# A change to a kernel

A Trainium2 kernel in Tile. Each change is traced through the code before it is run; then its result is given, and at the end why.

## The inputs

From the reference program:

~~~python
D_MODEL = 1024
BATCH = 1
SEQ = 512
DEPTH = 1
GRID_W = 64
CTX_LEN = 256
N_HEADS = 8
N_KV_HEADS = 2
HEAD_DIM = 128
ROPE_THETA = 10000.0
Q_BLOCK = 128
CONV_DIM = 512
CONV_WIDTH = 31
FFN_DIM = 2816
FFN_CONV_WIDTH = 3
EPS = 1e-6
Q_DIM = N_HEADS * HEAD_DIM
KV_DIM = N_KV_HEADS * HEAD_DIM
IN_DIM = Q_DIM + 2 * KV_DIM + 2 * CONV_DIM + 2 * D_MODEL
SPLITS = (Q_DIM, Q_DIM + KV_DIM, Q_DIM + 2 * KV_DIM, Q_DIM + 2 * KV_DIM + 2 * CONV_DIM)
kernel_name = 'hybrid_gqa_conformer_convglu_dit_block'
_drawn_inputs = setup_inputs
def setup_inputs(seed: int = 0) -> dict:
    key = jax.random.key(seed)
    ks = jax.random.split(key, 24)
    def nrm(k, shape, scale):
        return jax.random.normal(k, shape, jnp.float32) * scale
    return {
        'x': nrm(ks[0], (BATCH, SEQ, D_MODEL), 1.0),
        'c': nrm(ks[1], (BATCH, D_MODEL), 1.0),
        'ctx': nrm(ks[2], (BATCH, CTX_LEN, D_MODEL), 1.0),
        'c_ctx': nrm(ks[3], (D_MODEL,), 1.0),
        'w_mod': nrm(ks[4], (DEPTH, D_MODEL, 6 * D_MODEL), 0.5 * D_MODEL ** -0.5),
        'b_mod': nrm(ks[5], (DEPTH, 6 * D_MODEL), 0.02),
        'norm1_g': 1.0 + nrm(ks[6], (DEPTH, D_MODEL), 0.02),
        'w_in': nrm(ks[7], (DEPTH, D_MODEL, IN_DIM), D_MODEL ** -0.5),
        'q_norm_g': 1.0 + nrm(ks[8], (DEPTH, HEAD_DIM), 0.02),
        'k_norm_g': 1.0 + nrm(ks[9], (DEPTH, HEAD_DIM), 0.02),
        'w_attn_out': nrm(ks[10], (DEPTH, Q_DIM, D_MODEL), Q_DIM ** -0.5),
        'conv_dw_w': nrm(ks[11], (DEPTH, CONV_WIDTH, CONV_DIM), CONV_WIDTH ** -0.5),
        'conv_dw_b': nrm(ks[12], (DEPTH, CONV_DIM), 0.02),
        'conv_ln_g': 1.0 + nrm(ks[13], (DEPTH, CONV_DIM), 0.02),
        'conv_ln_b': nrm(ks[14], (DEPTH, CONV_DIM), 0.02),
        'w_conv_out': nrm(ks[15], (DEPTH, CONV_DIM, D_MODEL), CONV_DIM ** -0.5),
        'w_out': nrm(ks[16], (DEPTH, D_MODEL, D_MODEL), D_MODEL ** -0.5),
        'norm2_g': 1.0 + nrm(ks[17], (DEPTH, D_MODEL), 0.02),
        'w_up': nrm(ks[18], (DEPTH, D_MODEL, 2 * FFN_DIM), D_MODEL ** -0.5),
        'ffn_dw_w': nrm(ks[19], (DEPTH, FFN_CONV_WIDTH, FFN_DIM), FFN_CONV_WIDTH ** -0.5),
        'ffn_dw_b': nrm(ks[20], (DEPTH, FFN_DIM), 0.02),
        'w_down': nrm(ks[21], (DEPTH, FFN_DIM, D_MODEL), FFN_DIM ** -0.5),
        'final_g': 1.0 + nrm(ks[22], (D_MODEL,), 0.02),
    }
def setup_inputs(seed=0):
    import zlib
    import numpy as np
    out = dict(_drawn_inputs(seed))
    spreads = {}
    factors = {'ctx': 8.0,
     'c_ctx': 3.155,
     'b_mod': 2.851,
     'norm1_g': 8.0,
     'q_norm_g': 8.0,
     'k_norm_g': 8.0,
     'conv_dw_b': 22.758,
     'conv_ln_g': 34.018,
     'conv_ln_b': 35.22,
     'norm2_g': 8.0,
     'ffn_dw_b': 23.725,
     'final_g': 8.132}
    for name, (base, spread) in spreads.items():
        noise = np.random.default_rng([zlib.crc32(name.encode()), seed]).standard_normal(out[name].shape)
        drawn = base * np.exp(spread * noise) if base else spread * noise
        out[name] = __import__('jax').numpy.asarray(drawn.astype(out[name].dtype))
    for name, factor in factors.items():
        out[name] = (out[name] * factor).astype(out[name].dtype)
    return out
~~~

## The kernel

This version passes the check below.

~~~python
from contextlib import ExitStack, contextmanager
import numpy as np
import concourse.bass as bass
import concourse.tile as tile
from concourse import mybir
from concourse.masks import make_identity
F32 = mybir.dt.float32
F32R = mybir.dt.float32r
AF = mybir.ActivationFunctionType
ALU = mybir.AluOpType
AX = mybir.AxisListType
P = 128
D = 1024
KT = D // P
T = 512
TT = T // P
CTX = 256
NH = 8
HD = 128
CONV = 512
CT = CONV // P
TAPS = 31
FFN = 2816
FT = FFN // P
EPS = 1e-6
GRID_W = 64
THETA = 10000.0
CH = 2048
GROUPS = ((0, 11), (11, 7), (18, 4))
CB = 2 * 512 + 32
FIRST = "m0 x0 r0 m1 w0 a0 r1 m2 w1 r2 a1 b0 m3 r3 a2 b1 a3 b2 b3"
WHOLE = (("sh1", 0), ("sc1", 0), ("sc1", 1))
Q_ORDER = "quqqq|uusfufsfsfsf"
KV_LAG, Q_LAG = 3, 3
KV_TAPS = (3, 4, 4, 3, 3, 2, 2, 1, 3, 2, 0, 2, 0, 0, 1, 1, 2, 1, 0, 0)
HEAD_TAPS = (0, 0, 0, 1, 1, 1, 1, 0)
GATE_TAPS = (6, 8, 4)
EARLY, AHEAD = 48, 6
HEAD_FILL = (2, 4, 5, 4, 5, 4, 4, 4)
PV_FIRST = (3, 4, 5)
LN_AT = (3, 4, 6)
MOD_IN = (0, 5, 6, 9, 11, 11)
MOD_OUT = (1, 6, 7, 10, 12, 12)
V_C, V_CC, V_BMOD, V_N1, V_N2 = 0, 8, 16, 64, 72
V_CW, V_CB, V_LG, V_LB = 80, 204, 208, 212
V_FW, V_FB = 216, 282
NV = 304
def cols(w, lo, hi):
    k = w.shape[0] // P
    return w[:, lo:hi].reshape(k, P, hi - lo).transpose(1, 0, 2).reshape(P, -1)
def krows(w, k0, k1, lo, hi):
    return cols(w[k0 * P : k1 * P], lo, hi)
def layout(inp):
    f = lambda n: np.asarray(inp[n])
    w_mod = f("w_mod")[0]
    w_in = f("w_in")[0]
    perm = np.concatenate([np.arange(0, HD, 2), np.arange(1, HD, 2)])
    nqk = (NH + 2) * HD
    qk = w_in[:, :nqk].reshape(D, NH + 2, HD)[:, :, perm].reshape(D, nqk)
    chunks, at = [], {}
    def put(name, a):
        at[name] = len(chunks)
        if a.shape[1] < CH:
            a = np.concatenate([a, np.zeros((P, CH - a.shape[1]), a.dtype)], 1)
        chunks.append(a)
    two = lambda p, q: np.concatenate([p, q], 1)
    w_up, w_dn = f("w_up")[0], f("w_down")[0]
    w_ao, w_co, w_o = f("w_attn_out")[0], f("w_conv_out")[0], f("w_out")[0]
    for j in range(4):
        put(("sc1", j), cols(w_mod, D + 256 * j, D + 256 * j + 256))
        put(("sh1", j), cols(w_mod, 256 * j, 256 * j + 256))
    for name, o in (("g1", 2 * D), ("sh2", 3 * D), ("sc2", 4 * D), ("g2", 5 * D)):
        for j in range(4):
            put((name, j), krows(w_mod, 4 * (j % 2), 4 * (j % 2) + 4, o + 512 * (j // 2), o + 512 * (j // 2) + 512))
    u0, g0 = 1536, 2560
    blk = lambda w, o, i, n=P: cols(w, o + n * i, o + n * i + n)
    for i in range(CT):
        put(("u", i), two(blk(w_in, u0 + CONV, i), blk(w_in, u0, i)))
    kv = np.concatenate([qk[:, D:], w_in[:, 1280:1536]], 1)
    for h in range(2):
        put(("kv", h), krows(kv, 4 * h, 4 * h + 4, 0, 512))
        put(("q0", h), krows(qk, 4 * h, 4 * h + 4, 0, 512))
        put(("q1", h), krows(qk, 4 * h, 4 * h + 4, 512, 1024))
    for j in range(0, 4, 2):
        put(("ga", j // 2), two(blk(w_in, g0, j), blk(w_in, g0, j + 1)))
        put(("ya", j // 2), two(blk(w_ao, 0, j), blk(w_ao, 0, j + 1)))
    for j in range(4, KT):
        put(("gy", j), two(blk(w_in, g0, j), blk(w_ao, 0, j)))
    gb = [blk(w_in, g0 + D, j) for j in range(KT)]
    yb = [blk(w_co, 0, j) for j in range(KT)]
    for j in range(2):
        put(("gz", j), two(gb[2 * j], gb[2 * j + 1]))
    for j in range(4, KT):
        put(("gz", j - 2), two(gb[j], yb[j - 4]))
    for j in range(4, KT, 2):
        put(("gz", 4 + j // 2), two(yb[j], yb[j + 1]))
    for j in range(2):
        for h in range(2):
            put(("wo", j, h), krows(w_o, 4 * h, 4 * h + 4, 512 * j, 512 * j + 512))
    for i in range(FT):
        put(("f", i), two(blk(w_up, 0, i), blk(w_up, FFN, i)))
    for f0, nf in GROUPS:
        for j in range(2):
            for k in range(f0, f0 + nf, 4):
                put(("wd", k, j), krows(w_dn, k, min(k + 4, f0 + nf), 512 * j, 512 * j + 512))
    wts = np.stack(chunks)
    vc = lambda a: a.reshape(-1, P).T
    cw = f("conv_dw_w")[0].reshape(TAPS, CT, P).transpose(2, 1, 0).reshape(P, CT * TAPS)
    fw = f("ffn_dw_w")[0].reshape(3, FT, P).transpose(2, 1, 0).reshape(P, FT * 3)
    vecs = np.concatenate(
        [
            vc(f("c")[0]), vc(f("c_ctx")), vc(f("b_mod")[0]), vc(f("norm1_g")[0]),
            vc(f("norm2_g")[0]), cw, vc(f("conv_dw_b")[0]), vc(f("conv_ln_g")[0]),
            vc(f("conv_ln_b")[0]), fw, vc(f("ffn_dw_b")[0]),
        ],
        1,
    )
    rows = np.concatenate(
        [f("q_norm_g")[0][perm], f("k_norm_g")[0][perm], f("b_mod")[0][2 * D : 3 * D],
         f("b_mod")[0][5 * D :], f("final_g")]
    )[None, :]
    half = HD // 2
    inv = np.float32(THETA) ** (-np.arange(0, half, 2, dtype=np.float32) / np.float32(half))
    r = np.repeat(np.arange(T // GRID_W, dtype=np.float32), GRID_W)
    col = np.tile(np.arange(GRID_W, dtype=np.float32), T // GRID_W)
    ang = np.concatenate([r[:, None] * inv, col[:, None] * inv], -1).astype(np.float32)
    cs = np.stack([np.cos(ang), np.sin(ang)]).astype(np.float32)
    rope = cs.reshape(2, TT, P, half).transpose(2, 0, 1, 3).reshape(P, 2 * TT * half)
    arrays = {
        "x": f("x")[0], "ctx": f("ctx")[0], "wts": wts, "vecs": vecs, "rows": rows,
        "rope": rope,
    }
    return {k: np.ascontiguousarray(v) for k, v in arrays.items()}, at
def body(tc, x_d, ctx_d, wts_d, vecs_d, rows_d, rope_d, out_d, at):
    nc = tc.nc
    es = ExitStack()
    V, S, G, PE = nc.vector, nc.scalar, nc.gpsimd, nc.tensor
    def pool(name, bufs=1, stack=es, **kw):
        return stack.enter_context(tc.tile_pool(name=name, bufs=bufs, reuse_waits="tile", **kw))
    def psum(name, stack):
        return pool(name, 1, stack, space=bass.MemoryType.PSUM)
    hlp = pool("hlp")
    cst = pool("cst")
    wp = pool("wp")
    slot = [cst.tile([P, 2, T], F32R, name=f"s{i}") for i in range(19)]
    cbuf = [cst.tile([P, CB], F32, name=f"cb{i}") for i in range(CT)]
    def split(src, hi, lo):
        a = S.copy(hi, src)
        b = V.tensor_tensor(lo, src, hi.bitcast(F32), ALU.subtract)
        return a.ins, b.ins
    def fetch(name, n=CH):
        raw = wp.tile([P, CH], F32, tag="raw", name="raw", bufs=3)
        nc.sync.dma_start(raw[:, :n], wts_d[at[name], :, :n])
        return raw
    done = []
    def weights(name, w, n=CH):
        raw = fetch(name, n)
        out = []
        for o in range(0, n, 1024):
            m = min(1024, n - o)
            t = hlp.tile([P, 2, 1024], F32R, tag="hl", name="hl", bufs=4)
            done[:] = split(raw[:, o : o + m], t[:, 0, :m], t[:, 1, :m])
            out.append(t[:, :, :m].rearrange("p a (k c) -> p a k c", c=w))
        return out
    def mm3(out, l, r, start, stop):
        l, r = (a if isinstance(a, tuple) else (a[:, 0], a[:, 1]) for a in (l, r))
        PE.matmul(out, lhsT=l[0], rhs=r[0], start=start, stop=False)
        PE.matmul(out, lhsT=l[0], rhs=r[1], start=False, stop=False)
        PE.matmul(out, lhsT=l[1], rhs=r[0], start=False, stop=stop)
    def mm_k(o, w, src, n=KT):
        for k in range(n):
            mm3(o, w[:, :, k], src[k], k == 0, k == n - 1)
    tok = lambda t, n=P: slice(t * P, t * P + n)
    flat = lambda t: t.rearrange("p a b -> p (a b)")
    vecs = cst.tile([P, NV], F32, name="vecs")
    nc.sync.dma_start(vecs, vecs_d)
    ident = cst.tile([P, P], F32, name="ident")
    make_identity(nc, ident)
    ones = cst.tile([P, P], F32, name="ones")
    G.memset(ones, 1.0)
    mhalf = cst.tile([P, 4], F32, name="mhalf")
    G.memset(mhalf, -0.5)
    vcol = lambda o, n=1: vecs[:, o : o + n]
    gq = cst.tile([P, 2, HD], F32, name="gq")
    def rsqrt(dst, ss, n, f=1.0):
        V.tensor_scalar(dst, ss, f / n, f * EPS, ALU.mult, ALU.add)
        G.tensor_tensor(dst, dst, mhalf[:, : dst.shape[1]], ALU.pow)
    cs = cst.tile([P, KT, 2], F32, name="cs")
    th = cst.tile([P, 16], F32, name="th")
    S.activation(th, vcol(V_C, 16), AF.Tanh, scale=0.5)
    V.scalar_tensor_tensor(th, th, 1.0, vcol(V_C, 16), ALU.add, ALU.mult)
    V.tensor_scalar(cs, th.rearrange("p (c k) -> p k c", c=2), 0.5, None, ALU.mult)
    bs = cst.tile([P, 16], F32, name="bs")
    V.tensor_scalar(bs[:, 0:8], vcol(V_BMOD + 8, 8), 1.0, None, ALU.add)
    V.tensor_scalar(bs[:, 8:16], vcol(V_BMOD + 32, 8), 1.0, None, ALU.add)
    cwh = vcol(V_CW, CT * TAPS)
    V.tensor_scalar(cwh, cwh, 0.5, None, ALU.mult)
    A1, B1, A1c, B1c, A2, B2 = (cst.tile([P, 8], F32, name=f"m{i}") for i in range(6))
    def small(n, tag):
        return cst.tile([P, n], F32, tag=tag, name=tag, bufs=4)
    def gemv_steps(part, r, k0, c):
        for k in range(r.shape[1]):
            s = cs[:, k0 + k, c : c + 1]
            if k0 + k == 0:
                yield V.tensor_scalar(part, r[:, k], s, None, ALU.mult)
            else:
                yield V.scalar_tensor_tensor(part, r[:, k], s, part, ALU.mult, ALU.add)
    def gemv(*a):
        for _ in gemv_steps(*a):
            pass
    def new_part():
        return cst.tile([P, 512], F32, tag="part", name="part", bufs=2)
    def to_cols(pt, part, n):
        for h in range(n):
            PE.matmul(pt[:, h : h + 1], lhsT=part[:, tok(h)], rhs=ones[:, 0:1], start=True, stop=True)
    def half_row(name, jj):
        part = new_part()
        for h in range(2):
            raw = fetch((name, 2 * jj + h))
            gemv(part, raw.rearrange("p (k c) -> p k c", c=512), 4 * h, 0)
        return part
    sixths = (("g1", 0), ("g1", 1), ("sc2", 0), ("sc2", 1), ("sh2", 0), ("sh2", 1))
    parts = {}
    def mod2(i):
        parts[i] = half_row(*sixths[i])
    def mod2_steps(i):
        n, jj = sixths[i]
        raw = [fetch((n, 2 * jj + h)) for h in range(2)]
        for _ in range(AHEAD):
            yield None
        parts[i] = new_part()
        for h in range(2):
            yield from gemv_steps(parts[i], raw[h].rearrange("p (k c) -> p k c", c=512), 4 * h, 0)
    def gate_row(pt, dst, part, j, f):
        PE.matmul(pt, lhsT=ones, rhs=part, start=True, stop=True)
        d = dst[:, 512 * j : 512 * j + 512]
        V.tensor_tensor(d, pt, d, ALU.add)
        if f != 1.0:
            V.tensor_scalar(d, d, f, None, ALU.mult)
    def normed(xt, xn, junk):
        ss, rs = small(1, "ss"), small(1, "rs")
        S.activation(junk, xt, AF.Square, accum_out=ss)
        rsqrt(rs, ss, D)
        V.tensor_scalar(xn, xt, rs, None, ALU.mult)
    pP = ExitStack()
    hx = slot[0:8]
    kx = slot[8:10]
    kc = [slot[10][:, :, g * CTX : (g + 1) * CTX] for g in range(2)]
    hc = [slot[11 + k // 2][:, :, (k % 2) * CTX : (k % 2) * CTX + CTX] for k in range(KT)]
    qT = slot[15:19] + slot[11:15]
    vs = [(cst.tile([P, HD], F32R, name=f"va{s}"), cst.tile([P, HD], F32, name=f"vb{s}")) for s in range(6)]
    yp = pool("yp")
    y4 = lambda shape, dt=F32: yp.tile(shape, dt, tag="y", name="y", bufs=2)
    p0s = ExitStack()
    ps = psum("ps0", p0s)
    acc = lambda: ps.tile([P, 512], F32, tag="acc", name="acc", bufs=2)
    trp = lambda: ps.tile([P, 512], F32, tag="tr", name="tr", bufs=2)
    bank = lambda: ps.tile([P, 512], F32, tag="bank", name="bank", bufs=4)
    pA = ExitStack()
    tp = pool("tp", stack=pA)
    tmp = lambda: tp.tile([P, T], F32, tag="tmp", name="tmp", bufs=3)
    TABq = tp.tile([P, 2, TT, HD], F32, tag="tabq", name="tabq", bufs=1)
    mark = [None]
    def heads(a):
        return a.rearrange("p (h c) -> p h c", c=HD)
    def head_scale(src, n, f, rs, junk):
        ss = small(4, "ssq")
        for h in range(n):
            S.activation(junk[:, tok(h)], src[:, tok(h)], AF.Square, accum_out=ss[:, h : h + 1])
        rsqrt(rs, ss[:, :n], HD, f)
    def roped(src, n, t, tab, out, b):
        a, b, src = heads(out), heads(b), heads(src)
        V.tensor_tensor(a[:, :n], src[:, :n], tab[:, 0, t : t + 1, :].broadcast_to([P, n, HD]), ALU.mult)
        V.tensor_tensor(b[:, :n], src[:, :n], tab[:, 1, t : t + 1, :].broadcast_to([P, n, HD]), ALU.mult)
        V.tensor_tensor(a[:, :n, 0:64], a[:, :n, 0:64], b[:, :n, 64:128], ALU.subtract)
        mark[0] = V.tensor_tensor(a[:, :n, 64:128], a[:, :n, 64:128], b[:, :n, 0:64], ALU.add).ins
        return a
    qs = cst.tile([P, 2, TT, 4], F32, name="qs")
    def q_norm(src, c, t, out):
        b = tmp()
        head_scale(src, 4, HD, qs[:, c, t], b)
        return roped(src, 4, t, TABq, out, b)
    def q_put(a, c, t):
        pt = trp()
        for h in range(4):
            PE.transpose(pt[:, tok(h)], a[:, h], ident)
        for h in range(4):
            d = qT[4 * c + h][:, :, tok(t)]
            split(pt[:, tok(h)], d[:, 0], d[:, 1])
    def project(o, wq, src, h, t):
        for k in range(4):
            kk = 4 * h + k
            w = wq[k] if len(wq) == 4 else wq[k // 2][:, :, k % 2]
            mm3(o, src[kk][:, :, tok(t)], w, kk == 0, kk == KT - 1)
    with ExitStack() as p0:
        sp = pool("sp", stack=p0)
        kt = lambda: sp.tile([P, 256], F32, tag="kt", name="kt", bufs=8)
        qt = lambda: sp.tile([P, T], F32, tag="qt", name="qt", bufs=4)
        def kv_norm(src, s):
            rs, qn = small(4, "rsq"), kt()
            head_scale(src, 2, 1.0, rs[:, :2], qn)
            for h in range(2):
                S.activation(qn[:, tok(h)], src[:, tok(h)], AF.Copy, scale=rs[:, h : h + 1])
            split(src[:, 256:384], vs[s][0], vlo[:, s])
            S.copy(vs[s][1], src[:, 384:512])
            if s < TT:
                return roped(qn, 2, s, TABk, kt(), qn)
            qn = heads(qn)
            mark[0] = V.tensor_tensor(qn, qn, gq[:, 1:2, :].broadcast_to([P, 2, HD]), ALU.mult).ins
            return qn
        def kv_put(a, s):
            pt = trp()
            for g in range(2):
                PE.transpose(pt[:, tok(g)], a[:, g], ident)
            for g in range(2):
                d = kx[g][:, :, tok(s)] if s < TT else kc[g][:, :, tok(s - TT)]
                split(pt[:, tok(g)], d[:, 0], d[:, 1])
        xt = [cbuf[t][:, 0:D] for t in range(TT)]
        ct = [y4([P, D]) for t in range(2)]
        def modulated(src, k, a, b, dst, n):
            pt = trp()
            for t in range(n):
                PE.transpose(pt[:, tok(t)], src[t][:, tok(k)], ident)
            w = n * P
            h = tmp()
            S.activation(h[:, :w], pt[:, :w], AF.Identity, bias=b[:, k : k + 1], scale=a[:, k : k + 1])
            return split(h[:, :w], dst[:, 0], dst[:, 1])
        cs4 = sp.tile([P, KT, 32], F32, name="cs4")
        G.memset(cs4, 0.0)
        V.tensor_copy(cs4[:, :, 0:2], cs)
        sel = sp.tile([P, 2], F32, name="sel")
        V.tensor_tensor(sel, ident[:, 0:2], ident[:, 32:34], ALU.add)
        for i in (64, 96):
            V.tensor_tensor(sel, sel, ident[:, i : i + 2], ALU.add)
        def mod_rows(name, j):
            r = fetch((name, j)).rearrange("p (k c) -> p k c", c=256)
            pt = acc()
            if (name, j) in WHOLE:
                n = 2
                for k in range(KT):
                    PE.matmul(pt[0:n, 0:256], lhsT=cs[:, k], rhs=r[:, k], start=k == 0, stop=k == KT - 1)
            else:
                n = P
                for k in range(KT):
                    q = 32 * (k % 4)
                    PE.matmul(
                        pt[q : q + 32, 0:256], lhsT=cs4[:, k], rhs=r[:, k], start=k < 4, stop=k >= 4,
                        tile_position=(0, q),
                    )
            row = sp.tile([n, 256], F32, tag="row", name="row", bufs=2)
            V.tensor_copy(row, pt[0:n, 0:256])
            return row, sel if n == P else ident[0:2, 0:2]
        def to_col2(pt, row):
            for h in range(2):
                PE.matmul(pt[:, 2 * h : 2 * h + 2], lhsT=row[0][:, tok(h)], rhs=row[1], start=True, stop=True)
            return pt[:, 0:4].rearrange("p (h c) -> p c h", c=2)
        ub = [[bank(), bank()], [bank(), bank()]]
        wu = {}
        def mod_x(j):
            s = slice(2 * j, 2 * j + 2)
            pt = acc()
            r1 = mod_rows("sh1", j)
            r2 = mod_rows("sc1", j)
            sc = to_col2(pt[:, 4:8], r2)
            for i, a in enumerate((A1, A1c)):
                V.tensor_tensor(a[:, s], sc[:, i], bs[:, s], ALU.add)
                V.tensor_tensor(a[:, s], a[:, s], vcol(V_N1, 8)[:, s], ALU.mult)
            sh = to_col2(pt[:, 0:4], r1)
            for i, b in enumerate((B1, B1c)):
                V.tensor_tensor(b[:, s], sh[:, i], vcol(V_BMOD, 8)[:, s], ALU.add)
        def rows_x(j):
            for k in (2 * j, 2 * j + 1):
                modulated(xt, k, A1, B1, hx[k], TT)
        def u_mm(j, ks):
            for k in ks:
                for i in range(2):
                    mm3(ub[j][i], wu[j][i][:, :, k], hx[k], k == 0, k == KT - 1)
        after = []
        for op in FIRST.split():
            n = int(op[1])
            if op[0] == "x":
                for t in range(TT):
                    nc.sync.dma_start(xt[t], x_d[tok(t), :])
                for t in range(TT):
                    normed(xt[t], xt[t], flat(slot[8 + t]))
            elif op[0] == "m":
                mod_x(n)
            elif op[0] == "r":
                with ExitStack() as q:
                    for i in after:
                        q.enter_context(tc.issue_after(i))
                    rows_x(n)
            elif op[0] == "w":
                wu[n] = weights(("u", n), P)
                after = list(done)
            else:
                u_mm("ab".index(op[0]), (2 * n, 2 * n + 1))
        cin = [b[:, 0 : T + TAPS - 1] for b in cbuf]
        cacc = [b[:, CB - T : CB] for b in cbuf]
        def glu_b(b):
            tb = tmp()
            S.activation(tb, b, AF.Tanh, scale=0.5)
            return tb
        def glu_a(i, tb, a):
            V.scalar_tensor_tensor(cin[i][:, 15 : 15 + T], tb, 1.0, a, ALU.add, ALU.mult)
            G.memset(cin[i][:, 0:15], 0.0)
            G.memset(cin[i][:, 15 + T :], 0.0)
        for i in range(2):
            glu_a(i, glu_b(ub[i][0]), ub[i][1])
        for t in range(2):
            nc.sync.dma_start(ct[t], ctx_d[tok(t), :])
            normed(ct[t], ct[t], flat(slot[8 + t]))
        TABk = sp.tile([P, 2, TT, HD], F32, name="tabk")
        rp = sp.tile([P, T], F32, name="rp")
        nc.sync.dma_start(gq, rows_d[:, 0:256].partition_broadcast(P))
        nc.sync.dma_start(rp, rope_d)
        rp = rp.rearrange("p (a t c) -> p a t c", a=2, t=TT)
        for i, tab in ((1, TABk), (0, TABq)):
            for ab in range(2):
                for h in range(2):
                    s = slice(h * 64, h * 64 + 64)
                    V.tensor_tensor(tab[:, ab, :, s], rp[:, ab], gq[:, i : i + 1, s].broadcast_to([P, TT, 64]), ALU.mult)
        def conv_taps():
            for i in range(CT):
                for j in range(TAPS):
                    w = cwh[:, i * TAPS + j : i * TAPS + j + 1]
                    if j == 0:
                        yield V.tensor_scalar(cacc[i], cin[i][:, 0:T], w, vcol(V_CB + i), ALU.mult, ALU.add)
                    else:
                        yield V.scalar_tensor_tensor(cacc[i], cin[i][:, j : j + T], w, cacc[i], ALU.mult, ALU.add)
        def conv_steps():
            m = None
            for n, op in enumerate(conv_taps()):
                yield op
                if n + 1 == EARLY:
                    m = mod2_steps(0)
                if m:
                    for op in m:
                        if op is None:
                            break
                        yield op
                    else:
                        m = None
        taps = conv_steps()
        def conv(n):
            with tc.issue_after(mark[0]):
                for _ in range(n):
                    next(taps, None)
        kv_taps = iter(KV_TAPS)
        pk = [bank() for t in range(TT)] + [None, None]
        raw = fetch(("kv", 0))
        for k in range(4):
            split(raw[:, 512 * k : 512 * k + 512], qT[k][:, 0], qT[k][:, 1])
        wk = qT[0:4], weights(("kv", 1), 512)
        for t in range(TT):
            project(pk[t], wk[0], hx, 0, t)
            for k in (2 * t, 2 * t + 1):
                mark[0] = modulated(ct, k, A1c, B1c, hc[k], 2)[1]
            conv(next(kv_taps))
        vlo = y4([P, 8, HD], F32R)
        puts, now = [], [0]
        def put(lag, f, *a):
            puts.append((now[0] + lag, f, a))
        def tick():
            now[0] += 1
            while puts and puts[0][0] <= now[0]:
                _, f, a = puts.pop(0)
                f(*a)
        for t in range(TT):
            project(pk[t], wk[1], hx, 1, t)
            tick()
            put(KV_LAG, kv_put, kv_norm(pk[t], t), t)
            conv(next(kv_taps))
        def conv_u(i):
            w = weights(("u", i), P)
            for g in range(2):
                o = acc()
                for k in range(KT):
                    mm3(o, w[g][:, :, k], hx[k], k == 0, k == KT - 1)
                    if k == 3:
                        yield
                if g == 0:
                    tb = glu_b(o)
                else:
                    glu_a(i, tb, o)
                yield
        pk[4:] = [acc(), acc()]
        wq = weights(("q0", 0), 512)
        for t in range(2):
            project(pk[4 + t], wk[0], hc, 0, t)
            tick()
            conv(next(kv_taps))
        for t in range(2):
            project(pk[4 + t], wk[1], hc, 1, t)
            tick()
            put(KV_LAG, kv_put, kv_norm(pk[4 + t], 4 + t), 4 + t)
            conv(next(kv_taps))
        pq = [bank() for t in range(TT)]
        for t in range(TT):
            if t == 1:
                wq1 = weights(("q0", 1), 512)
            project(pq[t], wq, hx, 0, t)
            tick()
            conv(next(kv_taps))
        u = conv_u(2)
        t = 0
        q_in, q_out = Q_ORDER.split("|")
        for op in q_in:
            if op == "q":
                project(pq[t], wq1, hx, 1, t)
                tick()
                put(Q_LAG, q_put, q_norm(pq[t], 0, t, qt()), 0, t)
                conv(next(kv_taps))
                t += 1
            else:
                next(u)
                tick()
        p0s.close()
        ps = psum("ps1", pP)
        two = lambda: ps.tile([P, 2, 512], F32, tag="sc", name="sc", bufs=2)
    with ExitStack() as p1:
        ap_ = pool("ap_", stack=p1)
        pr = {}
        def scores(h, t):
            sc = flat(two())[:, : T + CTX]
            q = qT[h][:, :, tok(t)]
            mm3(sc[:, 0:T], q, kx[h // 4], True, True)
            mm3(sc[:, T : T + CTX], q, kc[h // 4], True, True)
            mx, sm = small(1, "ss"), small(1, "rs")
            V.tensor_reduce(mx, sc, AX.X, ALU.max, negate=True)
            pt = ap_.tile([P, T + CTX], F32, tag="pr", name="pr", bufs=7)
            r = qs[:, h // 4, t, h % 4 : h % 4 + 1]
            V.tensor_tensor(mx, mx, r, ALU.mult)
            S.activation(pt, sc, AF.Exp, bias=mx, scale=r, accum_out=sm)
            mark[0] = V.reciprocal(sm, sm).ins
            S.activation(pt, pt, AF.Copy, scale=sm)
            pr[h, t] = pt
        def fillers():
            wq = weights(("q1", 0), 512) + weights(("q1", 1), 512)
            qa = {}
            for t in range(TT):
                o = acc()
                for k in range(KT):
                    mm3(o, hx[k][:, :, tok(t)], wq[k // 2][:, :, k % 2], k == 0, k == KT - 1)
                    if k == 3:
                        yield
                    if k == 0 and t:
                        q_put(qa[t - 1], 1, t - 1)
                qa[t] = q_norm(o, 1, t, tmp())
                yield
            yield
            q_put(qa[3], 1, 3)
            yield
            yield from conv_u(3)
            for j in range(2):
                yl.append(y4([P, 2, T]))
                for i, w in enumerate(weights(("ga", j), P)):
                    o = acc()
                    for k in range(KT):
                        mm3(o, w[:, :, k], hx[k], k == 0, k == KT - 1)
                        if k == 3:
                            yield
                    S.activation(yl[j][:, i], o, AF.Tanh, scale=0.5)
                    yield
        yl = []
        fill = fillers()
        pv = {}
        t = 0
        for op in q_out:
            if op == "s":
                while any(f is q_put and a[2] == t for _, f, a in puts):
                    tick()
                scores(0, t)
                t += 1
            else:
                next(u if op == "u" else fill)
                tick()
        assert not puts
        vx = lambda s: kx[0][:, :, tok(s)] if s < TT else kc[0][:, :, tok(s - TT)]
        def values(h, s, pT):
            if s == 0:
                pv[h] = acc()
            v = (vs[s][0], vlo[:, s]) if h < 4 else (vx(s)[:, 0], vx(s)[:, 1])
            mm3(pv[h], v, pT, s == 0, s == 5)
            if s == 5:
                split(pv[h], qT[h][:, 0], qT[h][:, 1])
        last = None
        for h in range(NH):
            for s in range(6):
                pt = trp()
                for t in range(TT):
                    PE.transpose(pt[:, tok(t)], pr[h, t][:, tok(s)], ident)
                if h % 4 == s == 0:
                    plo = tp.tile([P, 2, T], F32R, tag="tabq", name="plo", bufs=1) if h else y4([P, 2, T], F32R)
                pT = ap_.tile([P, T], F32R, tag="pT", name="pT", bufs=3), plo[:, s % 2]
                split(pt, *pT)
                if h == 3:
                    split(vs[s][1], vx(s)[:, 0], vx(s)[:, 1])
                if h in PV_FIRST and last is not None:
                    values(*last)
                if s < TT and h + 1 < NH:
                    scores(h + 1, s)
                if h not in PV_FIRST and last is not None:
                    values(*last)
                last = (h, s, pT)
                conv(HEAD_TAPS[h])
                if s >= HEAD_FILL[h]:
                    next(fill, None)
        values(*last)
        for _ in fill:
            pass
    pA.close()
    pP.close()
    attn = qT
    pE = ExitStack()
    p2 = ExitStack()
    ps = psum("ps2", pE)
    acc = lambda: ps.tile([P, 512], F32, tag="acc", name="acc", bufs=8)
    rows = pool("rows", stack=pE)
    g1b = rows.tile([P, D], F32, name="g1b")
    ex = [rows.tile([P, 2, T], F32R, name="ex")]
    bp = pool("bp", stack=p2)
    tmp = lambda: bp.tile([P, T], F32, tag="tmp", name="tmp", bufs=3)
    ya = [yl[j // 2][:, j % 2] for j in range(4)] + [bp.tile([P, T], F32, name=f"ya{j}") for j in range(4)]
    nc.scalar.dma_start(g1b, rows_d[:, 256 : 256 + D].partition_broadcast(P))
    def branch_a(j, w):
        o = acc()
        mm_k(o, w, attn)
        V.scalar_tensor_tensor(ya[j], ya[j], 1.0, o, ALU.add, ALU.mult)
    def mod2_out(i):
        n, jj = sixths[i]
        if n == "g1":
            return gate_row(acc(), g1b, parts[i], jj, 0.5)
        pt = acc()
        to_cols(pt, parts[i], 4)
        d = slice(4 * jj, 4 * jj + 4)
        if n == "sc2":
            V.tensor_tensor(A2[:, d], pt[:, 0:4], bs[:, 8 + 4 * jj : 12 + 4 * jj], ALU.add)
            V.tensor_tensor(A2[:, d], A2[:, d], vcol(V_N2 + 4 * jj, 4), ALU.mult)
        else:
            V.tensor_tensor(B2[:, d], pt[:, 0:4], vcol(V_BMOD + 24 + 4 * jj, 4), ALU.add)
    def mod2_step(n):
        for i in range(6):
            if MOD_OUT[i] == n:
                mod2_out(i)
        for i in range(1, 6):
            if MOD_IN[i] == n:
                mod2(i)
    def chan_sum(tiles):
        s_ = bp.tile([P, T], F32, tag="ln", name="ln", bufs=2)
        V.tensor_tensor(s_, tiles[0], tiles[1], ALU.add)
        V.tensor_tensor(s_, s_, tiles[2], ALU.add)
        V.tensor_tensor(s_, s_, tiles[3], ALU.add)
        return s_
    co = slot[8:11] + ex
    sq = [c[:, 0:T] for c in cin]
    def ln_mean():
        mu = bp.tile([P, T], F32, tag="ln", name="mu", bufs=2)
        o = acc()
        PE.matmul(o, lhsT=ones, rhs=chan_sum(cacc), start=True, stop=True)
        S.activation(mu, o, AF.Copy, scale=1.0 / CONV)
        for i in range(CT):
            V.tensor_tensor(cacc[i], cacc[i], mu, ALU.subtract)
            S.activation(sq[i], cacc[i], AF.Square)
        return chan_sum(sq)
    def ln_var(s_):
        o = acc()
        to_cols(o, s_, TT)
        rc = small(4, "rsq")
        rsqrt(rc, o[:, 0:TT], CONV)
        for t in range(TT):
            V.tensor_scalar(s_[:, tok(t)], ident, rc[:, t : t + 1], None, ALU.mult)
    def ln_out(s_):
        rs = acc()
        PE.matmul(rs, lhsT=ones, rhs=s_, start=True, stop=True)
        for i in range(CT):
            z, tz = cacc[i], sq[i]
            V.tensor_tensor(z, z, rs, ALU.mult)
            S.activation(z, z, AF.Identity, bias=vcol(V_LB + i), scale=vcol(V_LG + i))
            S.activation(tz, z, AF.Tanh, scale=0.5)
            V.scalar_tensor_tensor(z, tz, 1.0, z, ALU.add, ALU.mult)
            S.activation(co[i][:, 0], z, AF.Copy, scale=0.5)
            V.scalar_tensor_tensor(co[i][:, 1], z, 0.5, co[i][:, 0].bitcast(F32), ALU.mult, ALU.subtract)
    M = hx
    gbs = []
    def gate_b(w):
        o = acc()
        mm_k(o, w, hx)
        gb = bp.tile([P, T], F32, tag="gb", name="gb", bufs=5)
        S.activation(gb, o, AF.Tanh, scale=0.5)
        gbs.append(gb)
    def merged(j, w):
        o = acc()
        mm_k(o, w, co, CT)
        t = tmp()
        V.scalar_tensor_tensor(t, gbs[j], 1.0, o, ALU.add, ALU.mult)
        V.tensor_tensor(ya[j], ya[j], t, ALU.add)
    def gy(j):
        wg, wy = weights(("gy", j), P)
        o = acc()
        mm_k(o, wg, hx)
        S.activation(ya[j], o, AF.Tanh, scale=0.5)
        branch_a(j, wy)
    def steps():
        yield
        for j in range(4, 8):
            gy(j)
            yield
        for j in range(2):
            for i, w in enumerate(weights(("ya", j), P)):
                branch_a(2 * j + i, w)
                yield
        for j in range(2):
            for i, w in enumerate(weights(("gz", j), P)):
                gate_b(w)
                yield
    for n, _ in enumerate(steps()):
        if n < LN_AT[0]:
            for _ in range(GATE_TAPS[n]):
                next(taps, None)
        if n == LN_AT[0]:
            for _ in taps:
                pass
            s_ = ln_mean()
        if n == LN_AT[1]:
            ln_var(s_)
        if n == LN_AT[2]:
            ln_out(s_)
        mod2_step(n)
    for j in range(2, 6):
        wg, wy = weights(("gz", j), P, 1536)
        gate_b(wg)
        merged(j - 2, wy)
    for j in range(6, 8):
        w = weights(("gz", j), P, 1024)[0]
        merged(2 * j - 8, w[:, :, 0:4])
        merged(2 * j - 7, w[:, :, 4:8])
    for j in range(KT):
        split(ya[j], M[j][:, 0], M[j][:, 1])
    p2.close()
    fp = pool("fp", stack=pE)
    tmp = lambda: fp.tile([P, T], F32, tag="tmp", name="tmp", bufs=4)
    g2b, fgb = flat(yl[0]), flat(yl[1])
    extra = [fp.tile([P, 2, T], F32R, name=f"e{i}") for i in range(2)]
    x2 = [b[:, 0:D] for b in cbuf]
    for t in range(TT):
        nc.sync.dma_start(x2[t], x_d[tok(t), :])
    ws = slot[11:19] + slot[8:11] + ex
    wo = {}
    for j, h in ((0, 0), (0, 1), (1, 0)):
        raw = fetch(("wo", j, h))
        for k in range(4):
            wo[j, 4 * h + k] = d = ws.pop(0)
            split(raw[:, 512 * k : 512 * k + 512], d[:, 0], d[:, 1])
    for i, w in enumerate(weights(("wo", 1, 1), 512)):
        wo[1, 4 + 2 * i], wo[1, 5 + 2 * i] = w[:, :, 0], w[:, :, 1]
    hx2 = M
    def out_proj(t, j):
        o = acc()
        for k in range(KT):
            mm3(o, M[k][:, :, tok(t)], wo[j, k], k == 0, k == KT - 1)
        m = tmp()
        d = slice(512 * j, 512 * j + 512)
        V.tensor_tensor(m, o, g1b[:, d], ALU.mult)
        V.tensor_tensor(x2[t][:, d], x2[t][:, d], m, ALU.add)
    def norm2(t):
        xn = fp.tile([P, D], F32, tag="xn", name="xn", bufs=2)
        normed(x2[t], xn, xn)
        return xn
    def norm2_t(t, xn):
        for kk in range(2):
            pt = acc()
            for k in range(4):
                PE.transpose(pt[:, tok(k)], xn[:, tok(4 * kk + k)], ident)
            for k in range(4):
                k_ = 4 * kk + k
                h = tmp()
                S.activation(h[:, :P], pt[:, tok(k)], AF.Identity, bias=B2[:, k_ : k_ + 1], scale=A2[:, k_ : k_ + 1])
                d = hx2[k_][:, :, tok(t)]
                split(h[:, :P], d[:, 0], d[:, 1])
    for t, j in ((0, 0), (1, 0), (0, 1), (1, 1)):
        out_proj(t, j)
    xa = norm2(0), norm2(1)
    out_proj(2, 0)
    norm2_t(0, xa[0])
    out_proj(2, 1)
    norm2_t(1, xa[1])
    xa = norm2(2)
    out_proj(3, 0)
    out_proj(3, 1)
    norm2_t(2, xa)
    xa = norm2(3)
    act_free = slot[8:19] + ex + extra
    act = {}
    ap1s = [fp.tile([P, T + 2], F32, name=f"ap{i}") for i in range(2)]
    for t in ap1s:
        G.memset(t[:, 0:1], 0.0)
        G.memset(t[:, T + 1 : T + 2], 0.0)
    nc.scalar.dma_start(fgb, rows_d[:, 256 + 2 * D :].partition_broadcast(P))
    def up_mm(o, w, lo=0, hi=T):
        for k in range(KT):
            mm3(o[:, lo:hi], w[:, :, k], hx2[k][:, :, lo:hi], k == 0, k == KT - 1)
    def up_out(f, a, b):
        ap1 = ap1s[f % 2]
        S.copy(ap1[:, 1 : T + 1], a)
        fw = lambda j: vcol(V_FW + 3 * f + j)
        cv = tmp()
        V.tensor_scalar(cv, ap1[:, 1 : T + 1], fw(1), vcol(V_FB + f), ALU.mult, ALU.add)
        V.scalar_tensor_tensor(cv, ap1[:, 0:T], fw(0), cv, ALU.mult, ALU.add)
        V.scalar_tensor_tensor(cv, ap1[:, 2 : T + 2], fw(2), cv, ALU.mult, ALU.add)
        S.activation(cv, cv, AF.Gelu_apprx_tanh)
        V.tensor_tensor(cv, cv, b, ALU.mult)
        act[f] = d = act_free[f % len(act_free)]
        split(cv, d[:, 0], d[:, 1])
    def up(f):
        wa, wb = weights(("f", f), P)
        a, b = acc(), acc()
        up_mm(a, wa)
        up_mm(b, wb)
        up_out(f, a, b)
    def residual(t, po, lo, hi):
        m = tmp()[:, : hi - lo]
        V.tensor_tensor(m, po, g2b[:, lo:hi], ALU.mult)
        V.tensor_tensor(x2[t][:, lo:hi], x2[t][:, lo:hi], m, ALU.add)
    def down(po, t, f, w, f0, nf):
        mm3(po, act[f][:, :, tok(t)], w, f == f0, f == f0 + nf - 1)
    def last_rows(t, w, f0, nf):
        o = fp.tile([P, D], F32, tag="xn", name="o", bufs=2)
        e, rs = small(4, "rsq")[:, :1], small(1, "rs")
        cuts = (0, 512, 1024) if t < TT - 1 else (0, 512, 768, 1024)
        for lo, hi in zip(cuts, cuts[1:]):
            po = acc()[:, : hi - lo]
            for i in range(nf):
                v = w[lo // 512][i // 2][:, :, i % 2, lo % 512 : lo % 512 + hi - lo]
                down(po, t, f0 + i, v, f0, nf)
            residual(t, po, lo, hi)
            ss = small(1, "ss")
            S.activation(o[:, lo:hi], x2[t][:, lo:hi], AF.Square, accum_out=ss)
            if lo == 0:
                V.tensor_scalar(e, ss, 1.0 / D, EPS, ALU.mult, ALU.add)
            else:
                V.scalar_tensor_tensor(e, ss, 1.0 / D, e, ALU.mult, ALU.add)
        G.tensor_tensor(rs, e, mhalf[:, :1], ALU.pow)
        V.tensor_tensor(x2[t][:, 0:512], x2[t][:, 0:512], fgb[:, 0:512], ALU.mult)
        S.activation(o[:, 0:512], x2[t][:, 0:512], AF.Copy, scale=rs)
        nc.scalar.dma_start(out_d[tok(t), 0:512], o[:, 0:512])
        V.scalar_tensor_tensor(o[:, 512:], x2[t][:, 512:], rs, fgb[:, 512:], ALU.mult, ALU.mult)
        nc.sync.dma_start(out_d[tok(t), 512:], o[:, 512:])
    first = [(weights(("f", f), P), acc(), acc()) for f in range(2)]
    for f, lo in ((0, 0), (1, 0), (0, 256), (1, 256)):
        w, a, b = first[f]
        up_mm(a, w[0], lo, lo + 256)
        up_mm(b, w[1], lo, lo + 256)
        if (f, lo) == (1, 0):
            norm2_t(3, xa)
        if lo:
            up_out(f, a, b)
    nc.scalar.dma_start(g2b, rows_d[:, 256 + D : 256 + 2 * D].partition_broadcast(P))
    for f0, nf in GROUPS:
        for f in range(max(f0, 2), f0 + nf):
            up(f)
            if f in (6, 8):
                part = half_row("g2", (f - 6) // 2)
            if f in (7, 9):
                gate_row(acc(), g2b, part, (f - 7) // 2, 1.0)
        if nf > 4:
            for j in range(2):
                po = [acc() for _ in range(TT)]
                for k in range(f0, f0 + nf, 4):
                    n = min(4, f0 + nf - k)
                    w = weights(("wd", k, j), 512, 512 * n)
                    for t in range(TT):
                        for i in range(n):
                            down(po[t], t, k + i, w[i // 2][:, :, i % 2], f0, nf)
                for t in range(TT):
                    residual(t, po[t], 512 * j, 512 * j + 512)
        else:
            w = [weights(("wd", f0, j), 512, 512 * nf) for j in range(2)]
            for t in range(TT):
                last_rows(t, w, f0, nf)
    pE.close()
    es.close()
def kernel(**inputs):
    import concourse.bacc as bacc
    from concourse.bass_utils import run_bass_kernel_spmd as run
    arrays, at = layout(inputs)
    nc = bacc.Bacc("TRN2", target_bir_lowering=False, num_devices=1)
    d = {
        n: nc.dram_tensor(f"in_{n}", a.shape, F32, kind="ExternalInput").ap()
        for n, a in arrays.items()
    }
    out = nc.dram_tensor("out_0", (T, D), F32, kind="ExternalOutput").ap()
    with tile.TileContext(nc) as tc:
        body(tc, d["x"], d["ctx"], d["wts"], d["vecs"], d["rows"], d["rope"], out, at)
    r = run(nc, [{f"in_{n}": a for n, a in arrays.items()}], core_ids=[0])
    return r.results[0]["out_0"].reshape(1, T, D)
~~~

## The check

Each version is built for the chip and then run in the instruction-level simulator with its race detector on. The run must end, and the outputs must be finite and agree with the reference within bounds. A version can fail by a data race, a semaphore race, a deadlock, NaN or inf, wrong values, a read of memory that it has not written, or a refusal by the build. The simulator fills memory that was never written with NaN and refuses most reads of bytes that still belong to an earlier tile. Tile gives a tile its slot at its first write; tiles of one tag take their slots in the order in which the code first writes them, while other ready work may be reordered; a deadlock over slots is found when the kernel is built.

## Change 1, to the kernel above

~~~diff
--- before.py
+++ after.py
@@ -164,6 +164,7 @@
         return out
     def mm3(out, l, r, start, stop):
         l, r = (a if isinstance(a, tuple) else (a[:, 0], a[:, 1]) for a in (l, r))
+        out, r = out[:, ::-1], (r[0][:, ::-1], r[1][:, ::-1])
         PE.matmul(out, lhsT=l[0], rhs=r[0], start=start, stop=False)
         PE.matmul(out, lhsT=l[0], rhs=r[1], start=False, stop=False)
         PE.matmul(out, lhsT=l[1], rhs=r[0], start=False, stop=stop)
~~~

### Trace

1. The diff has one hunk, one line inside `mm3`: `out, r = out[:, ::-1], (r[0][:, ::-1], r[1][:, ::-1])`. It touches the free-dimension order of the PSUM output and of the two moving halves. `l`, the flags, tags, pools, semaphores and tile shapes stay. No allocation changes, so a space sum is not needed.

2. Do the indices pair up? A matmul gives `out[m, n] = sum_k l[k, m] * r[k, n]`. For N = 512, stream position 0 reads moving column 511 and writes output column 511; position 256 reads 255 and writes 255; position 511 reads 0 and writes 0. Both operands are reversed once, so every column holds the value it held before. The contraction dimension and the stationary operand are unreversed, and each column's three-term order is the same. The values agree.

3. Is `r` always a pair of two-dimensional operands? The line above makes a non-tuple `a` into `(a[:, 0], a[:, 1])`. `hx[k]` is `[P, 2, 512]`, giving two `[P, 512]`. In `project`, `wq[k // 2][:, :, k % 2]` is `[P, 2, 512]`, and `wq[k]` from `qT[0:4]` has the same shape. In `values`, `pT` is a tuple of a `[P, T]` tile and `plo[:, s % 2]`, also `[P, T]`. In `last_rows`, `v` is `[P, 2, 512]` or `[P, 2, 256]`. All accept two indices, and a tile object sliced this way becomes a view.

4. Is `out` always two-dimensional and inside one bank? `acc()` is `[P, 512]` fp32, 2048 bytes, one bank. `scores` passes `sc[:, 0:T]` (bank 0 of the pair) and `sc[:, T : T + CTX]`, 256 columns of the second bank. `up_mm` passes `o[:, lo:hi]` with 256 or 512 columns. Reversed, the second scores output starts at column 767 and descends to 512: 767 * 4 = 3068 bytes down to 2048, all in the second bank. The bank of the start address is the bank of every element, so the zero region that `start=True` clears is unchanged.

5. Do two groups in one bank collide through the clear? `up_mm` for `lo = 0` runs before `lo = 256` in the same tile, and the second `start` clears bits for the whole bank. The first half was complete by then (k = 7 with stop), so only its bits are lost, not its data. Reversal inside each half does not join them. That closes.

6. Does ordering change? Each access covers the same bytes as before: columns lo to hi - 1 of the same tile. The readers (`split(pv[h], ...)`, `S.activation(tb, b, ...)`, `V.tensor_reduce(mx, sc, ...)`) name the same ranges. Tile builds its dependencies from access history, and the same ranges conflict, so no wait should disappear.

7. Is a step of -1 legal on the new operands? The output pattern becomes `[-1, 512]` from the last element; the moving pattern is likewise `[-1, 512]` on F32R tiles. The Trainium skill's PSUM page says a non-contiguous pattern slows matmuls significantly, which concerns speed. The SBUF page says later dims are element steps along the partition and reports a backwards step measured on VectorE reads, not on TensorE. Element alignment holds: column 511 is byte 2044, a multiple of 4.

8. Does the F32R mode add a demand? Every `mm3` operand in SBUF is F32R (`slot`, `hl`, `pT`, `plo`, `vlo`, `va`, `ex`, `extra`), whereas the odd or narrow products (`to_cols` with N = 1, `mod_rows`, `to_col2`) use plain F32 operands. The replicated mode therefore only ever ran with dense ascending rows of even length. Whether the builder takes a descending pattern for this dtype, on the moving side or the PSUM output, is not settled by printed lines; the Trainium skill does not say.

9. Weighing: values, banks, clears and ordering all close by steps 2 to 6, so no runtime fault follows. The riskiest new access is the descending F32R matmul, first met at `u_mm` with `ub[0][0]` and `hx[0]`. If it is accepted, the version passes; if it is not, the failure is met at build, before any value exists. Since the new pattern sits on the output and on the moving operand of a special dtype in every `mm3`, a refusal by the build is judged slightly more likely than acceptance, with the doubt stated.

Verdict before the run: the build refuses it (chance of passing: 44 in 100).

### Result

The version passed the check. It also gave the right result on a Trainium2 chip.

## Why change 1 passed

A near version was refused by the build:

~~~text
AssertionError: matmul: the stationary operand (lhsT) lowers to [[2048, 128], [-1, 128]], whose free dimension has a negative step; the compiler back end reads the stationary operand back to front, so lhsT cannot be reversed (the compiler back end: "RHS AP cannot have negative stride")
  line 895, in kernel: body(tc, d["x"], d["ctx"], d["wts"], d["vecs"], d["rows"], d["rope"], out, at)
  line 398, in body: u_mm("ab".index(op[0]), (2 * n, 2 * n + 1))
  line 378, in u_mm: mm3(ub[j][i], wu[j][i][:, :, k], hx[k], k == 0, k == KT - 1)
  line 168, in mm3: PE.matmul(out, lhsT=l[0], rhs=r[0], start=start, stop=False)
~~~

From that version to this one:

~~~diff
--- before.py
+++ after.py
@@ -74,5 +74,5 @@
             put((name, j), krows(w_mod, 4 * (j % 2), 4 * (j % 2) + 4, o + 512 * (j // 2), o + 512 * (j // 2) + 512))
     u0, g0 = 1536, 2560
-    blk = lambda w, o, i, n=P: cols(w, o + n * i, o + n * i + n).reshape(P, -1, n)[:, :, ::-1].reshape(P, -1)
+    blk = lambda w, o, i, n=P: cols(w, o + n * i, o + n * i + n)
     for i in range(CT):
         put(("u", i), two(blk(w_in, u0 + CONV, i), blk(w_in, u0, i)))
@@ -161,9 +161,9 @@
             t = hlp.tile([P, 2, 1024], F32R, tag="hl", name="hl", bufs=4)
             done[:] = split(raw[:, o : o + m], t[:, 0, :m], t[:, 1, :m])
-            v = t[:, :, :m].rearrange("p a (k c) -> p a k c", c=w)
-            out.append(v[:, :, :, ::-1] if w == P else v)
+            out.append(t[:, :, :m].rearrange("p a (k c) -> p a k c", c=w))
         return out
     def mm3(out, l, r, start, stop):
         l, r = (a if isinstance(a, tuple) else (a[:, 0], a[:, 1]) for a in (l, r))
+        out, r = out[:, ::-1], (r[0][:, ::-1], r[1][:, ::-1])
         PE.matmul(out, lhsT=l[0], rhs=r[0], start=start, stop=False)
         PE.matmul(out, lhsT=l[0], rhs=r[1], start=False, stop=False)
~~~

The change holds because `out, r = out[:, ::-1], (r[0][:, ::-1], r[1][:, ::-1])` reverses the output and both moving halves together and leaves `l` alone. A matmul streams moving columns one by one, so stream position 0 reads column 511 and writes column 511, position 511 reads and writes column 0. Every column gets the same three products in the same order. The 256-column calls pair the same way, and each output stays in its bank, so `start=True` clears the same region.

The place where it could most easily have broken is the stationary operand. In the near version, `out.append(v[:, :, :, ::-1] if w == P else v)` reversed the weight view, and `u_mm` passes that view as `l`. The message names it: lhsT lowers to `[[2048, 128], [-1, 128]]`, and "lhsT cannot be reversed". The rule that decides is the message's: no negative step in the free dimension of the stationary operand. This version restores `out.append(t[:, :, :m].rearrange("p a (k c) -> p a k c", c=w))` and the plain `blk`, so `PE.matmul(out, lhsT=l[0], ...)` sees an ascending pattern. That the descending moving operand and PSUM output are accepted is shown by this run and by the right result on the chip.

The trace in hindsight. Steps 7 and 8 raised the legality of a step of -1 and left it open; step 9 turned that into a forecast of refusal: "a refusal by the build is judged slightly more likely than acceptance". It assumed, without a rule, that F32R matmuls might demand ascending rows. The printed lines gave no such rule: on the SBUF page later dims are element steps, and a backwards step is reported for VectorE reads. The printed change leaves lhsT ascending, which is what mattered for the refusal seen in the near version.

Step 8's phrase "The replicated mode" has no source in the printed code. Its "every `mm3` operand in SBUF is F32R" is correct. Its "dense" holds, since the rows selected from the F32R tiles are contiguous along the last dimension. Step 4's numbers stand: 767 * 4 = 3068, down to 2048. Step 5 says the halves of one tile run in order; `first` interleaves f = 0 and f = 1, but each tile's `lo = 0` half does come first.

To carry over. When a change reverses matmul operands, check that output and moving operand are reversed together and that lhsT keeps an ascending free dimension, since the build refuses a negative step there; an ascending-only rule for the moving operand is not supported by this case.
